# A change to a kernel

A Trainium2 kernel in raw Bass. Each change is traced through the code before it is run; then its result is given, and at the end why.

## The inputs

From the reference program:

~~~python
D_MODEL = 1024
BATCH = 1
SEQ = 2048
DEPTH = 1
ATTN_HEADS = 8
KV_HEADS = 2
Q_PER_KV = ATTN_HEADS // KV_HEADS
HEAD_DIM = 64
D_ATTN = ATTN_HEADS * HEAD_DIM
D_KV = KV_HEADS * HEAD_DIM
WINDOW = 128
BLOCK = 128
NUM_BUCKETS = 32
MAX_DISTANCE = 128
D_SSM = 512
SSM_GROUP = 16
N_SSM_GROUPS = D_SSM // SSM_GROUP
SSM_STATE = 64
N_DIRS = 2
N_BRANCHES = 2
EPS = 1e-6
NEG_INF = -1e30
D_IN = D_ATTN + 2 * D_KV + D_ATTN + 2 * D_SSM + N_BRANCHES * D_MODEL
SPLITS = (D_ATTN,
          D_ATTN + D_KV,
          D_ATTN + 2 * D_KV,
          2 * D_ATTN + 2 * D_KV,
          2 * D_ATTN + 2 * D_KV + D_SSM,
          2 * D_ATTN + 2 * D_KV + 2 * D_SSM)
D_MIX = D_MODEL
ATTN_HEADS_2 = 4
QK_NOPE_DIM = 128
QK_ROPE_DIM = 64
QK_HEAD_DIM = QK_NOPE_DIM + QK_ROPE_DIM
V_HEAD_DIM = 128
ATTN_WIDTH = ATTN_HEADS_2 * V_HEAD_DIM
Q_LORA_RANK = 256
KV_LORA_RANK = 128
ROPE_THETA = 10000.0
Q_BLOCK = 128
LRU_WIDTH = D_MIX - ATTN_WIDTH
LRU_HEADS = 4
CONV_WIDTH = 4
LRU_C = 8.0
def setup_inputs(seed=0):
    out = dict(first_inputs(seed))
    for name, value in second_inputs(seed + 1).items():
        if name != "x":
            out[name + "_2"] = value
    return out
def setup_inputs(seed=0):
    import zlib
    import numpy as np
    out = dict(_drawn_inputs(seed))
    spreads = {}
    factors = {'norm_gain': 5.748,
     'b_gate': 8.0,
     'attn_sink': 8.0,
     'ssm_a_re': 64.0,
     'ssm_a_im': 2.793,
     'ssm_log_dt': 2.903,
     'ssm_b_re': 3.746,
     'ssm_b_im': 3.616,
     'ssm_c_re': 3.399,
     'ssm_c_im': 3.391,
     'b_glu': 8.0,
     'norm1_g_2': 3.147,
     'q_a_norm_2': 7.001,
     'kv_a_norm_2': 4.613,
     'q_norm_2': 8.0,
     'k_norm_2': 8.0,
     'lru_ba_2': 28.549,
     'lru_bx_2': 20.953,
     'attn_out_norm_2': 11.848,
     'lru_out_norm_2': 11.089,
     'b_router_group_2': 17.292,
     'b_router_expert_2': 20.927,
     'conv_b_2': 2.756,
     'norm2_g_2': 4.729}
    for name, (base, spread) in spreads.items():
        noise = np.random.default_rng([zlib.crc32(name.encode()), seed]).standard_normal(out[name].shape)
        drawn = base * np.exp(spread * noise) if base else spread * noise
        out[name] = __import__('jax').numpy.asarray(drawn.astype(out[name].dtype))
    for name, factor in factors.items():
        out[name] = (out[name] * factor).astype(out[name].dtype)
    return out
~~~

## The kernel

This version passes the check below. Parts that the changes do not touch are left out, as marked.

~~~python
from contextlib import ExitStack
import numpy as np
import concourse.bass as bass
from concourse import mybir
F32 = mybir.dt.float32
I32 = mybir.dt.int32
U32 = mybir.dt.uint32
ALU = mybir.AluOpType
ACT = mybir.ActivationFunctionType
AX = mybir.AxisListType
ADD, SUB, MUL, MAX, MIN = ALU.add, ALU.subtract, ALU.mult, ALU.max, ALU.min
BYP = ALU.bypass
S, D, EPS = 2048, 1024, 1e-6
NT = S // 128
# ... lines 15 to 30 left out
    def inc(self, name, *event, by=1):
        self.count[name] = self.count.get(name, 0) + by
        if event:
            self.value[(name,) + event] = self.count[name]
        return self.sem(name), by
    def dma(self, name, *event):
        return self.inc(name, *event, by=16)
    def at(self, name, *event):
        if any(isinstance(x, int) and x < 0 for x in event):
            return self.sem(name), 0
        return self.sem(name), self.value[(name,) + event] if self.emits else 0
# ... lines 42 to 56 left out
        self.do, self.seen = engine, {}
    def wait_ge(self, sem, value):
        if value > self.seen.get(sem.name, 0):
            self.seen[sem.name] = value
            self.do.wait_ge(sem, value)
def build(nc, T, out):
    ctx = ExitStack()
    with ctx:
        K = Counts(nc, ctx)
        inc, dma, at, last = K.inc, K.dma, K.at, K.last
        arena = ctx.enter_context(nc.sbuf_tensor("arena", [128, 207 * 256], F32))
        pst = ctx.enter_context(nc.psum_tensor("pst", [128, 8, 512], F32))
        def reg(kb, *shape):
            o = int(round(kb * 256))
            n = 1
            for x in shape:
                n *= x
            assert o + n <= 207 * 256, (kb, shape)
            v = arena[:, o:o + n]
            if len(shape) == 2:
                v = v.rearrange("p (a b) -> p a b", a=shape[0])
            if len(shape) == 3:
                v = v.rearrange("p (a b c) -> p a b c", a=shape[0], b=shape[1])
            return v
# ... lines 81 to 94 left out
        def bank(i, n=512):
            return pst[:, i, 0:n]
        def bc(a, dim, shape):
            return a.unsqueeze(dim).to_broadcast(shape)
        def own(e, s):
            e.wait_ge(*last(s))
            return e.do
        def mm(t, o, pairs):
            for i, (l, r) in enumerate(pairs):
                x = t.do.matmul(o, l, r, start=(i == 0), stop=(i == len(pairs) - 1))
            return x
        def trs(t, pairs):
            for o, i in pairs:
                x = t.do.transpose(o, i, ident[0:i.shape[0], 0:i.shape[0]])
            return x
        def acopy(a, o, i, scale=None, bias=None):
            if scale is None and bias is None:
                return a.do.activation(o, i, ACT.Copy)
            return a.do.activation(o, i, ACT.Identity, bias=0.0 if bias is None else bias,
                                   scale=1.0 if scale is None else scale)
# ... lines 115 to 120 left out
        def tt(v, s, o, a, b, op, *event):
            own(v, s).tensor_tensor(o, a, b, op).then_inc(*inc(s, *event))
# ... lines 123 to 126 left out
        def sq_sum(a, s, junk, i, acc, *event):
            own(a, s).activation(junk, i, ACT.Square, accum_out=acc).then_inc(*inc(s, *event))
        SM = 192
        ident = reg(SM, 128)
        ones = reg(SM + 0.5, 128)
# ... lines 132 to 140 left out
        ss = cols[:, 16:32]
# ... lines 142 to 152 left out
        def po_const(p):
            p.do.memset(ident, 0.0).then_inc(*inc("const_po", "ident0"))
            p.do.memset(tri, 1.0).then_inc(*inc("const_po", "tri0"))
            p.do.memset(ones, 1.0).then_inc(*inc("const_po", "ones"))
# ... lines 157 to 172 left out
        def ac_norm(a):
            for j in range(4):
                a.wait_ge(*at(f"ld_x{j}", "x", j))
                for i in range(4 * j, 4 * j + 4):
                    jk = 4 + 2 * (i % 2)
                    sq_sum(a, "norm_ac", pst[:, jk:jk + 2, :], X[:, i, :], ss[:, i:i + 1], "sq", i)
                for k in range(0, 8, 2):
                    a.wait_ge(*at("ld_fg", "fgains"))
                    a.wait_ge(*at("norm_pe", "hT", j, k))
                    acopy(a, hT[:, k, j * 512:(j + 1) * 512], bank(k % 4),
                          scale=fgains[:, k:k + 1]).then_inc(*inc("norm_ac", "hT", j, k))
        def ve_norm(v):
            for j in range(4):
                v.wait_ge(*at("norm_ac", "sq", 4 * j + 3))
                rsqrt(v, "norm_ve", rin[:, 4 * j:4 * j + 4], ss[:, 4 * j:4 * j + 4], 1.0 / D, 4, "rin", j)
# ... lines 188 to 196 left out
        def te_norm(t):
            t.wait_ge(*at("const_po", "ident"))
            for j in range(4):
                t.wait_ge(*at("norm_ve", "xn", 4 * j + 3))
                for k in range(8):
                    b = k % 4
                    t.wait_ge(*(hT_evac(j, k - 4) if k >= 4 else hT_evac(j - 1, k + 4)))
                    trs(t, [(bank(b)[:, u * 128:(u + 1) * 128], X[:, 4 * j + u, k * 128:(k + 1) * 128])
# ... lines 205 to 209 left out
        def te_u(t):
# ... lines 211 to 214 left out
            t.wait_ge(*at("norm_ac", "sq", 15))
            for n in range(16):
# ... lines 217 to 219 left out
                mm(t, bank(b), [(hT[:, k, hf * 1024 + s:hf * 1024 + 1024:8], w3[:, k, :])
# ... lines 221 to 227 left out
            for g in range(0, G, 2):
                b = (g // 2) % 4
                t.wait_ge(*(at("u_ac", "Ug", g - 8) if g >= 8 else hT_evac(3, 4 + b)))
                trs(t, [(bank(b)[:, (2 * u + hf) * 128:(2 * u + hf + 1) * 128], Ust[:, hf, g + u, :])
                        for u in range(2) for hf in range(2)]).then_inc(*inc("u_pe", "Ug", g))
        def ac_u(a):
            for n in range(16):
                hf, s = n // 8, n % 8
                a.wait_ge(*at("u_pe", "Ust", n))
                acopy(a, Ust[:, hf, :, s * 16:s * 16 + 16],
# ... lines 238 to 246 left out
            for g in range(0, G, 2):
                a.wait_ge(*at("u_pe", "Ug", g))
                acopy(a, Ug[:, g:g + 2, :].rearrange("p a b -> p (a b)"),
# ... lines 250 to 257 left out
        def sp_bias(s):
            s.wait_ge(*at("norm_pe", "hT", 3, 7))
            s.do.dma_start(oh[0:33, :], T["onehot"]).then_inc(*dma("ld_par", "oh"))
            s.do.dma_start(tab[0:32, :], T["rel"]).then_inc(*dma("ld_par", "tab"))
            s.do.dma_start(nsk, T["sink"]).then_inc(*dma("ld_par", "nsk"))
# ... lines 263 to 267 left out
        def ve_bias(v):
            v.wait_ge(*at("norm_pe", "hT", 3, 7))
            v.do.memset(tab[32:33, :], -BIG).then_inc(*inc("bias_ve", "tab"))
            v.wait_ge(*at("ld_par", "nsk"))
            v.do.tensor_scalar(nsk, nsk, -1.0, None, MUL).then_inc(*inc("bias_ve", "nsk"))
        def te_bias_row(t):
            t.wait_ge(*at("ld_par", "nsk"))
            t.wait_ge(*at("bias_ve", "tab"))
            mm(t, bank(3)[0:8, :], [(tab[0:33, :], oh[0:33, :])]).then_inc(*inc("bias_pe", "brow"))
        def te_bias(t):
            t.wait_ge(*at("ld_bias", "biasR"))
            t.wait_ge(*at("bias_po", "rid"))
            for h in range(8):
                t.wait_ge(*at("bias_ac", "bias", h - 3))
                mm(t, bank(h % 3)[:, 0:384], [(rid, biasR[:, h, :])]).then_inc(*inc("bias_pe", "bias", h))
# ... lines 283 to 285 left out
        def ac_bias(a):
            for h in range(8):
                a.wait_ge(*at("bias_pe", "bias", h))
                acopy(a, biasB[:, h, :], bank(h % 3)[:, 0:384]).then_inc(*inc("bias_ac", "bias", h))
# ... lines 290 to 304 left out
        P_ = lambda i: prm[:, i, :]
# ... lines 306 to 331 left out
        def ve_prm(v):
# ... lines 333 to 355 left out
            sh, sq = P_(11), P_(12)
            v.wait_ge(*at("prm_ac", "sin4"))
            tt(v, q, s3, sq, sq, MUL)
# ... lines 359 to 365 left out
            abr, abi, wr = P_(16), P_(17), P_(18)
            tt(v, q, abr, ex, cs, MUL)
            tt(v, q, abi, ex, sn, MUL)
            tt(v, q, wr, V, ex, MUL)
            tt(v, q, wr, em, wr, SUB)
# ... lines 371 to 374 left out
            tt(v, q, s1, wr, are, MUL)
# ... lines 376 to 379 left out
            tt(v, q, s2, wr, aim, MUL)
# ... lines 381 to 422 left out
        def te_proj(t, n):
# ... lines 424 to 430 left out
            mm(t, bank(b), pairs).then_inc(*inc("proj_pe", "tile", n))
# ... lines 432 to 503 left out
        def sp_mat(s):
            for q4 in range(8):
                s.wait_ge(*at("prm_ve", "turns"))
                pw_stored(s, q4 - 1)
                s.do.dma_start(BC.rearrange("p a b c -> p (a b c)"), T["bc"][q4]).then_inc(*dma("ld_bc", "bc", q4))
# ... lines 509 to 538 left out
        def ve_lag(v, q4):
            q, o = "lag_ve", Hs[q4 % 2][:, :, 112:128]
            v.wait_ge(*at("ld_sgn", "dcol"))
            tt(v, q, dd, bc(ident[0:16, 0:16], 1, [16, 4, 16]), bc(dcol[0:16, 4 * q4:4 * q4 + 4], 2, [16, 4, 16]), MUL)
# ... lines 543 to 545 left out
        def ve_mat(v):
            q = "mat_ve"
            v.wait_ge(*at("prm_ve", "turns"))
            for q4 in range(8):
                c8_ = slice(8 * q4, 8 * q4 + 8)
                B1, B2, C1, C2 = (BC[:, k, :, :] for k in range(4))
                v.wait_ge(*at("ld_bc", "bc", q4))
# ... lines 553 to 556 left out
                cr, ci = bc(coef[:, 0, c8_], 2, [128, 8, 16]), bc(coef[:, 1, c8_], 2, [128, 8, 16])
# ... lines 558 to 568 left out
                for d in range(2):
# ... lines 570 to 577 left out
                    tt(v, q, x_, bc(ai, 3, sh_), bc(b2[:, ld, :], 2, sh_), MUL)
                    tt(v, q, o, bc(ar, 3, sh_), bc(b1[:, ld, :], 2, sh_), MUL)
# ... lines 580 to 584 left out
                    ar, ai = bc(ar, 3, sh_), bc(ai, 3, sh_)
                    k1, k2 = bc(C1[:, ld, :], 2, sh_), bc(C2[:, ld, :], 2, sh_)
# ... lines 587 to 597 left out
        def po_rot(p):
            q = "rot_po"
            p.wait_ge(*at("prm_ve", "turns"))
            for q2 in range(16):
# ... lines 602 to 605 left out
                for j in range(8):
                    n = 1 << j
                    uc = bc(Uj[:, 0, j, cl], 2, [128, 4, n])
                    us = bc(Uj[:, 1, j, cl], 2, [128, 4, n])
# ... lines 610 to 653 left out
        def te_s5_first(t, g):
# ... lines 655 to 658 left out
            trs(t, [(bank(1)[:, d * 128:(d + 1) * 128], BA[:, d, :]) for d in range(2)]
# ... lines 660 to 664 left out
        def ac_s5_first(a, g):
# ... lines 666 to 669 left out
            acopy(a, BPT[g % 2].rearrange("p d n -> p (d n)"), bank(1)[:, 0:256]).then_inc(*inc("s5_ac", "bp", g))
# ... lines 671 to 698 left out
        def ve_s5_gates(v, g):
# ... lines 700 to 703 left out
            for d in range(2):
                o = Gs[:, :, 0, 1:257] if d == 0 else Gs[:, :, 1, 255::-1]
                v.do.tensor_tensor(o, bc(Wst[:, d, :], 1, [128, 2, 256]), e[:, :, d, :], MUL
# ... lines 707 to 709 left out
        def te_s5_out(t, g):
# ... lines 711 to 714 left out
            mm(t, y_bank(g), [(Mq[g // 4 % 2][:, g % 4, :], Ug[:, g, :])] +
# ... lines 716 to 733 left out
        def late_tiles():
            made, acc, n = [], 0.0, PRE2
            for _ in range(4 * G + 1):
# ... lines 737 to 743 left out
                made.append(now)
            made[-1] += range(n, 16 * len(PARTS))
            return made
# ... lines 747 to 860 left out
        def te_glu(t):
# ... lines 862 to 864 left out
            for n in range(16):
# ... lines 866 to 872 left out
                mm(t, bank(4 + c), [(w3[:, k, m * 128:(m + 1) * 128], flat2(yT[k][:, 2 * c:2 * c + 2, :]))
# ... lines 874 to 913 left out
        def te_qkv(t):
# ... lines 915 to 917 left out
            for n in range(24):
# ... lines 919 to 923 left out
                if n < 16:
                    x = mm(t, qkv_bank(n), [(wq[:, k, m * 128:(m + 1) * 128], hT[:, k, us]) for k in range(8)])
                elif n < 20:
                    x = mm(t, qkv_bank(n), [(wkv_[:, k, 0:128], hT[:, k, us]) for k in range(8)])
                else:
                    for i in range(4 * u, 4 * u + 4):
                        x = mm(t, qkv_bank(n)[:, i % 4 * 128:(i % 4 + 1) * 128],
# ... lines 931 to 942 left out
        def ac_qkv(a):
            ac_mod(a)
            glu_done(a)
            for n in range(0, 24, 2):
# ... lines 947 to 950 left out
                acopy(a, o, i, scale=scale).then_inc(*inc("qkv_ac", "tile", n))
# ... lines 952 to 970 left out
        def sp_mod(s):
            glu_done(s)
            s.do.dma_start(ccol[:, 0:8], T["c"]).then_inc(*dma("ld_par", "c"))
# ... lines 974 to 981 left out
        def ac_mod(a):
            a.wait_ge(*at("ld_par", "c"))
# ... lines 984 to 1002 left out
        def te_mod(t, c):
# ... lines 1004 to 1006 left out
            if c // 2 in (2, 5):
                mm(t, bank(7), [(ones, m_)]).then_inc(*inc("mod_pe", "strip", c))
            else:
                for m in range(4):
                    x = t.do.matmul(bank(7)[:, m:m + 1], m_[:, m * 128:(m + 1) * 128], ones[:, 0:1], start=True,
# ... lines 1012 to 1104 left out
        def te_win_turn(t, j, u):
# ... lines 1106 to 1110 left out
            trs(t, [(bank(4 + x % 2)[:, i * 128:(i + 1) * 128], Pb[j % 4][:, i, u * 128:(u + 1) * 128])
                    for i in range(4)]).then_inc(*inc("win_pe", "PT", x))
        def any_win_turn(e, j, u):
# ... lines 1114 to 1120 left out
            else:
                acopy(e, PT[x % 4], bank(4 + x % 2)).then_inc(*inc("win_ac", "PT", x))
# ... lines 1123 to 1230 left out
        def te_br(t):
            win_done(t)
            for d in range(8):
                t.wait_ge(*at(f"ld_w{d % 2}", "w_br", d))
                for u in range(4):
                    us = slice(u * 512, (u + 1) * 512)
                    t.wait_ge(*(at("br_ve", "m1", d - 1, u) if d else br_bank_free(2 * u)))
                    mm(t, bank(2 * u), [(BW[d % 2][:, k, :], attnT[:, k, us]) for k in range(4)]
                       ).then_inc(*inc("br_pe", "attn", d, u))
                    t.wait_ge(*(at("br_ve", "m2", d - 1, u) if d else br_bank_free(2 * u + 1)))
                    mm(t, bank(2 * u + 1), [(BW[d % 2][:, 4 + k, :], ssmT[k][:, us]) for k in range(4)]
# ... lines 1242 to 1264 left out
        junk4 = reg(188, 1024)
        ss2, rin2 = cols[:, 144:160], cols[:, 160:176]
        WO = [reg(128, 8, 512), reg(144, 8, 512)]
        def h1_evac(i, hb):
            return at("out_ac" if hb else "out_ve", "h1", i, hb)
# ... lines 1270 to 1282 left out
        def te_out(t):
            br_done(t)
            for i in range(NT):
                for c in range(2):
# ... lines 1287 to 1289 left out
                    mm(t, bank(b), [(mgT(k)[:, i * 128:(i + 1) * 128], WO[c][:, k, :]) for k in range(8)]
# ... lines 1291 to 1293 left out
        def te_out_turn(t, j):
            t.wait_ge(*at("out_ve", "hn", j))
            for hb in range(2):
                b = 4 + 2 * (j % 2) + hb
                t.wait_ge(*h1_evac(j - 2, hb))
                trs(t, [(bank(b)[:, u * 128:(u + 1) * 128], hn[j % 2][:, (4 * hb + u) * 128:(4 * hb + u + 1) * 128])
                        for u in range(4)]).then_inc(*inc("out_pe", "h1", j, hb))
        def ve_out(v):
            q = "out_ve"
            br_done(v)
            for i in range(NT + 2):
# ... lines 1305 to 1321 left out
                if i < NT:
                    v.wait_ge(*at("out_ac", "ss", i))
                    rsqrt(v, q, rin[:, i:i + 1], ss[:, i:i + 1], 1.0 / D, 1)
# ... lines 1325 to 1332 left out
        def ac_out(a):
            q = "out_ac"
            br_done(a)
            for i in range(NT + 2):
                if i < NT:
                    a.wait_ge(*at("out_ve", "x1", i, 1))
                    sq_sum(a, q, junk4, x1[i % 2], ss[:, i:i + 1], "ss", i)
                if i >= 2:
# ... lines 1341 to 1343 left out
                    for u in range(4):
                        k = 4 + u
                        acopy(a, h1T(k)[:, j * 128:(j + 1) * 128], bank(5 + 2 * (j % 2))[:, u * 128:(u + 1) * 128],
                              scale=modc[:, 8 + k:9 + k], bias=modc[:, k:k + 1]
                              ).then_inc(*inc(q, *(["h1", j, 1] if u == 3 else [])))
                if i < NT:
                    a.wait_ge(*at("out_ve", "x2", i))
                    sq_sum(a, q, junk4, x1[i % 2], ss2[:, i:i + 1], "ss2", i)
        def h1_done(e):
            for hb in range(2):
                e.wait_ge(*h1_evac(NT - 1, hb))
# ... lines 1355 to 1423 left out
        def te_ll_project(t, n, g):
            hd, u = n // 4, n % 4
            t.wait_ge(*at(f"ld_w{hd % 2}", "w_lx", hd))
            for hb in range(2):
                t.wait_ge(*h1_evac(4 * u + 3, hb))
            t.wait_ge(*(at("ll_ac", "gl" if g else "xl", n - 1) if n else at("out_ve", "x1", NT - 2, g)))
            mm(t, bank(g), [(LX[hd % 2][:, k, 128 * g:128 * g + 128], h1T(k)[:, part(n)]) for k in range(8)]
               ).then_inc(*inc("ll_pe", "gl" if g else "xl", n))
        def te_ll_gates(t, n):
# ... lines 1433 to 1435 left out
            for g in range(2):
                t.wait_ge(*(at("ll_ac", "i" if g else "r", n - 1) if n else at("out_ve", "x1", NT - 1, g)))
                mm(t, bank(2 + g), [(lw[:, g, hd, :], xc[n % 2])]).then_inc(*inc("ll_pe", "i" if g else "r", n))
        def te_ll_sums(t, n):
            t.wait_ge(*at("ll_ac", "sq", n))
            t.wait_ge(*h1_evac(NT - 1, 1))
            for i in range(4):
                c = 4 * n + i
                x = t.do.matmul(bank(7)[:, c:c + 1], sqd[:, i * 128:(i + 1) * 128], ones[:, 0:1], start=True, stop=True)
            x.then_inc(*inc("ll_pe", "sums", n))
        def te_ll_lat(t, i):
            t.wait_ge(*at("ld_lat", "w_lat"))
            for hb in range(2):
                t.wait_ge(*h1_evac(i, hb))
            t.wait_ge(*(at("ll_ve", "raw", i - 2) if i >= 2 else h1_evac(NT - 2, i)))
            mm(t, bank(4 + i % 2)[:, 0:448], [(h1T(k)[:, i * 128:(i + 1) * 128], WL[:, k, :]) for k in range(8)]
# ... lines 1452 to 1458 left out
        def te_ll_turn(t, x):
# ... lines 1460 to 1462 left out
            trs(t, [(bank(6)[:, u * 128:(u + 1) * 128], LAT[:, (4 * j + u) % 8, m * 128:(m + 1) * 128])
                    for u in range(4)]).then_inc(*inc("ll_pe", "T", x))
        def any_ll_turn(e, x):
# ... lines 1466 to 1470 left out
            else:
                e.wait_ge(*at("ll_ve", "cos"))
                acopy(e, o, bank(6), scale=fgains[:, 16 + m:17 + m]).then_inc(*inc("ll_ac", "T", x))
# ... lines 1474 to 1491 left out
        def ac_ll_gates(a, n):
# ... lines 1493 to 1502 left out
            a.do.activation(mu, aa, ACT.Square).then_inc(*inc(q, "a2", n))
        def ac_ll(a):
# ... lines 1505 to 1507 left out
            for n in range(LJ + 1):
# ... lines 1509 to 1512 left out
                if n < LJ:
                    a.wait_ge(*at("ll_pe", "xl", n))
                    a.wait_ge(*at("ll_ve", "conv", n - 1))
                    acopy(a, xls[n % 2][:, 3:515], bank(0)).then_inc(*inc(q, "xl", n))
# ... lines 1517 to 1519 left out
                if n < LJ:
# ... lines 1521 to 1523 left out
                    a.wait_ge(*at(q, "sq", n - 3))
                    a.do.activation(gls[n % 3], bank(1), ACT.Gelu_apprx_tanh).then_inc(*inc(q, "gl", n))
                if n >= 1:
                    a.wait_ge(*at("ll_ve", "out", n - 1))
                    a.wait_ge(*at("ll_pe", "sums", n - 2))
                    a.do.activation(sqd, gls[(n - 1) % 3], ACT.Square).then_inc(*inc(q, "sq", n - 1))
# ... lines 1530 to 1538 left out
                if n < LJ:
                    a.wait_ge(*at("ll_ve", "raw", n))
                    c = n // 4 * 8 + n % 4
                    own(a, q).activation(ljunk, LAT[:, n % 8, 0:256], ACT.Square, scale=1.0 / 16,
                                         accum_out=ls[:, c:c + 1]).then_inc(*inc(q))
                    own(a, q).activation(ljunk[:, 0:128], LAT[:, n % 8, 256:384], ACT.Square, scale=128.0 ** -0.5,
# ... lines 1545 to 1630 left out
        def ve_ll_rope(v, j):
# ... lines 1632 to 1638 left out
            tt(v, q, kr4, kr4, bc(gkr, 1, [128, 4, 64]), MUL)
# ... lines 1640 to 1645 left out
        def ve_ll(v):
# ... lines 1647 to 1649 left out
            for n in range(LJ + 1):
# ... lines 1651 to 1666 left out
                if n == 2:
                    v.wait_ge(*at("ld_rope", "posc"))
                    own(v, q).tensor_copy(posf, posi).then_inc(*inc(q))
                    tt(v, q, an_, bc(posf, 2, [128, 16, 32]), bc(invf, 1, [128, 16, 32]), MUL)
# ... lines 1671 to 1687 left out
        def ve_ll_sums(v):
            v.wait_ge(*at("ll_pe", "sums", LJ - 1))
            own(v, "ll_ve").tensor_copy(lsq, bank(7)[:, 0:64]).then_inc(*inc("ll_ve", "sums"))
# ... lines 1691 to 1698 left out
        qn, kn = reg(64, 4, S), reg(0, 4, S)
# ... lines 1700 to 1711 left out
        def te_qk_project(t, i):
# ... lines 1713 to 1715 left out
            for c in range(2):
                t.wait_ge(*(at("qk_ve", "q", i - 1, c) if i else at("ll_ac", "gl", LJ - 1)))
                mm(t, bank(c)[:, 0:384], [(qlT[:, k, tk_], wqb[:, k, c * 384:(c + 1) * 384]) for k in range(2)]
                   ).then_inc(*inc("qk_pe", "q", i, c))
            for c in range(2):
                t.wait_ge(*(at("qk_ve", "v" if c else "k", i - 1) if i else at("ll_ac", "i", LJ - 1)))
                mm(t, bank(2 + c), [(kvT[:, tk_], wkv[:, c * 512:(c + 1) * 512])]).then_inc(*inc("qk_pe", "kv", i, c))
        def te_qk_turn(t, i):
            t.wait_ge(*at("qk_ve", "kt", i))
            t.wait_ge(*(at("qk_ac", "qn", i - 1) if i else at("ll_ve", "raw", NT - 1)))
            trs(t, [(bank(4)[:, h * 128:(h + 1) * 128], qt[:, 4 * (i % 2) + h, 0:128]) for h in range(4)]
                ).then_inc(*inc("qk_pe", "qn", i))
            t.wait_ge(*at("qk_ac", "kn", i - 1))
            trs(t, [(bank(6)[:, h * 128:(h + 1) * 128], kt[:, 4 * (i % 2) + h, :]) for h in range(4)]
                ).then_inc(*inc("qk_pe", "kn", i))
        def te_qk_rotated(t, i):
            t.wait_ge(*at("qk_po", "rq", i))
            t.wait_ge(*(at("qk_ve", "rT", i - 2) if i >= 2 else at("ll_ve", "sums")))
            trs(t, [(bank(5 + 2 * (i % 2))[:, c * 128:(c + 1) * 128], rq[:, i % 2, c * 128:(c + 1) * 128])
# ... lines 1735 to 1745 left out
        def ve_qk_evac(v, i):
            v.wait_ge(*at("qk_pe", "qn", i - 2))
# ... lines 1748 to 1761 left out
        def ve_qk_norm(v, i):
# ... lines 1763 to 1766 left out
            v.do.tensor_tensor(qt[:, half(i), :], qt[:, half(i), :], bc(r10[:, c:c + 4], 2, [128, 4, 192]), MUL
                               ).then_inc(*inc(q, "qt", i))
            v.do.tensor_tensor(kt[:, half(i), :], kt[:, half(i), :], bc(r10[:, c + 4:c + 8], 2, [128, 4, 128]), MUL
                               ).then_inc(*inc(q, "kt", i))
        def ve_qk_rotated(v, i):
            tk_ = slice(i * 128, (i + 1) * 128)
            b6 = bank(5 + 2 * (i % 2)).rearrange("p (a b) -> p a b", a=4)
            v.wait_ge(*at("qk_pe", "r", i))
            v.do.tensor_copy(kr_[:, :, tk_], b6[:, 2:4, :]).then_inc(*inc("qk_ve"))
            v.do.tensor_copy(qr[:, :, tk_], b6[:, 0:2, :]).then_inc(*inc("qk_ve", "rT", i))
# ... lines 1777 to 1789 left out
        def ac_qk_squares(a, i):
            q, c0 = "qk_ac", 8 * (i % 2)
            for h in range(8):
# ... lines 1793 to 1796 left out
                a.do.activation(junk[h % 2][:, 0:n], src, ACT.Square, accum_out=s10[:, c0 + h:c0 + h + 1]
# ... lines 1798 to 1805 left out
        def ac_qk_out(a, i):
            tk_ = slice(i * 128, (i + 1) * 128)
            a.wait_ge(*at("prm_ve", "qk_gain"))
            a.wait_ge(*at("qk_pe", "qn", i))
            acopy(a, qn[:, :, tk_], bank(4).rearrange("p (a b) -> p a b", a=4), scale=fgains[:, 19:20]
                  ).then_inc(*inc("qk_ac", "qn", i))
            a.wait_ge(*at("qk_pe", "kn", i))
            acopy(a, kn[:, :, tk_], bank(6).rearrange("p (a b) -> p a b", a=4), scale=fgains[:, 20:21]
# ... lines 1814 to 1823 left out
        def po_qk(p):
# ... lines 1825 to 1830 left out
            for i in range(NT):
                u, c = i % 2, 8 * (i % 2)
                p.wait_ge(*at("qk_ve", "qt", i))
                tt(p, q, qt[:, half(i), 128:192], qt[:, half(i), 128:192], bc(gqr, 1, [128, 4, 64]), MUL)
                s4, c4 = bc(sn_[:, i, :], 1, [128, 4, 32]), bc(cs_[:, i, :], 1, [128, 4, 32])
                xa, xb = qt[:, half(i), 128:160], qt[:, half(i), 160:192]
                own(p, q)
                p.do.tensor_tensor(rt[:, 0, :, 0:32], xa, s4, MUL).then_inc(*inc(q))
                p.do.tensor_tensor(rt[:, 0, :, 32:64], xb, s4, MUL).then_inc(*inc(q))
# ... lines 1840 to 1847 left out
                p.do.tensor_tensor(rqv[:, u, 1, :, :], bc(KR[:, i, :], 1, [128, 4, 64]),
                                   bc(r10[:, c + 4:c + 8], 2, [128, 4, 64]), MUL).then_inc(*inc(q, "rq", i))
# ... lines 1850 to 1920 left out
        def te_mla_score(t, n):
# ... lines 1922 to 1928 left out
            for x in range(2):
                t.do.matmul(o[x], qn[:, 2 * hp + x, tk_], kn[:, 2 * hp + x, ks], start=True, stop=False)
# ... lines 1931 to 1934 left out
        def ve_mla_score(v, n):
# ... lines 1936 to 1939 left out
            if c == i // 4:
                db = two[:, :, i % 4 * 128:i % 4 * 128 + 128]
                v.wait_ge(*at("mla_po", "cm"))
                v.do.tensor_tensor(db, db, bc(cm, 1, [128, 2, 128]), ADD).then_inc(*inc("mla_ve"))
# ... lines 1944 to 1948 left out
            if ends_row(n) and c:
# ... lines 1950 to 1953 left out
                tt(v, q, ff[:, r % 4, :, 0:c + 1], m, bc(mrow[:, r % 4, :], 2, [128, 2, c + 1]), SUB, "gap", r)
# ... lines 1955 to 1969 left out
        def ve_mla_factor(v, r):
# ... lines 1971 to 1983 left out
            tt(v, q, f, f, bc(d, 2, [128, 2, c]), MUL, "f", r)
        def te_mla_turn(t, n):
# ... lines 1986 to 1997 left out
            trs(t, pairs).then_inc(*inc("mla_pe", "PT", n))
        def any_mla_turn(e, n):
# ... lines 2000 to 2004 left out
            copy = vcopy if n % 2 else acopy
# ... lines 2006 to 2021 left out
        def any_mla_out(e, g, x):
            hp, p = MJOBS[g]
            e.wait_ge(*at("mla_pe", "PV", TURN_AT[g, x, p]))
            o, i = qn[:, 2 * hp + x, p * 256:p * 256 + 256], bank(6 + x)[:, 0:256]
            if x:
                acopy(e, o, i).then_inc(*inc("mla_ac", "O", g))
# ... lines 2028 to 2088 left out
            c, k = n // 8, n % 8
            v.wait_ge(*at(f"ld_w{c}", "w_out2"))
            w = WO2[c][:, k, :]
            v.do.scalar_tensor_tensor(out=w, in0=w, scalar=fgains[:, 21 + k:22 + k],
                                      in1=gate1[:, c * 512:c * 512 + 512], op0=MUL, op1=MUL
                                      ).then_inc(*inc("mix_ve", "w", c, k))
        x3 = [reg(40, 1024), reg(44, 1024)]
# ... lines 2096 to 2107 stand in the diff
            s.do.dma_start(wr.rearrange("p a b -> p (a b)"), T["w_rt"]).then_inc(*dma("ld_par", "w_rt"))
            s.do.dma_start(brb, T["b_rt"]).then_inc(*dma("ld_par", "b_rt"))
            for i in range(NT):
                s.wait_ge(*at("o2_ve", "x3", i - 2, 1))
                s.wait_ge(*at(f"st_x2{i % 2}", "x2", i))
                s.do.dma_start(xt2[i % 2], x2d[i]).then_inc(*dma(f"ld_xt{i % 2}", "x2", i))
                if i >= 1:
                    sp_o2_store(s, i - 1)
            sp_o2_store(s, NT - 1)
        def sp_o2_store(s, i):
            s.wait_ge(*at("o2_ve", "x3", i, 1))
            s.do.dma_start(out[i * 128:(i + 1) * 128, :], x3t(i)).then_inc(*dma(f"st_out{i % 2}", "x3", i))
            s.wait_ge(*at("o2_ve", "xn", i))
            s.do.dma_start(h2d[i * 128:(i + 1) * 128, :], xn[i % 2]).then_inc(*dma(f"st_h2{i % 2}", "h2", i))
# ... lines 2122 to 2133 stand in the diff
                        t.wait_ge(*at("mix_ve", "w", c, 7))
                        t.wait_ge(*at("o2_ve", "x3", i - 1, c))
                        mm(t, bank(2 * c), [(qn[:, k, tk_], WO2[c][:, k, :]) for k in range(4)])
                    t.wait_ge(*at("ld_mL", "mL", 3))
                    for c in range(2):
                        mm(t, bank(2 * c + 1), [(mL[k][:, tk_], WO2[c][:, 4 + k, :]) for k in range(4)]
                           ).then_inc(*inc("o2_pe", "x3", i, c))
                    if i == 0:
# ... lines 2142 to 2147 stand in the diff
                    for hb in range(2):
                        t.wait_ge(*at("o2_ac", "xnT", j - 1, hb))
# ... lines 2150 to 2164 stand in the diff
            own(v, q).tensor_copy(oss[:, four], bank(7)[:, four]).then_inc(*inc(q, "sums", b))
            rsqrt(v, q, orr[:, four], oss[:, four], 1.0 / 512, 4, "ra", b)
        def ve_o2(v):
# ... lines 2168 to 2174 stand in the diff
                        v.wait_ge(*at("o2_ac", "ss", i - 2))
                    for c in range(2):
                        sl_ = slice(c * 512, (c + 1) * 512)
                        x_ = x3t(i)[:, sl_]
                        v.wait_ge(*at("o2_pe", "x3", i, c))
                        v.wait_ge(*at(f"ld_xt{i % 2}", "x2", i))
                        v.do.scalar_tensor_tensor(out=x_, in0=bank(2 * c + 1), scalar=lsq[:, 16 + i:17 + i],
                                                  in1=xt2[i % 2][:, sl_], op0=MUL, op1=ADD).then_inc(*inc(q))
                        v.wait_ge(*at(q, "ra", i // 4))
                        stt(v, q, x_, bank(2 * c), orr[:, i:i + 1], x_, MUL, ADD, "x3", i, c)
                    v.wait_ge(*at("o2_ac", "ss", i))
                    rsqrt(v, q, rin[:, i:i + 1], ss[:, i:i + 1], 1.0 / D, 1)
                    v.wait_ge(*at("o2_pe", "xnT", i - 2, 1))
                    v.wait_ge(*at(f"st_h2{i % 2}", "h2", i - 2))
# ... lines 2189 to 2236 stand in the diff
        e8_ = reg(97.5, 16, 8)
        em_ = reg(98, 16, 8)
        ei = reg(98.5, 16, 8)
        gid = reg(99, 16)
        t16, u16 = reg(99.25, 16), reg(99.5, 16)
        gp = reg(99.75, 16)
# ... lines 2243 to 2271 left out
        def po_rt(p):
            mla_done(p)
            p.wait_ge(*at("mla_pe", "PV", len(TURNS) - 1))
            p.do.iota(io128, [[1, 128]], base=0, channel_multiplier=0, allow_small_or_imprecise_dtypes=True
                      ).then_inc(*inc("rt_po"))
            p.do.iota(tokS, [[128, 16]], base=-S, channel_multiplier=1, allow_small_or_imprecise_dtypes=True
                      ).then_inc(*inc("rt_po"))
# ... lines 2279 to 2285 stand in the diff
            t.wait_ge(*at("o2_ve", "sums", min(3, b + 2)))
            t.wait_ge(*at("rt_ve", "row", b - 1))
            t.do.matmul(bank(7)[:, 128:256], tri, both[:, batch(b), :].rearrange("p a b -> p (a b)"), start=True,
                        stop=False)
            t.do.matmul(bank(7)[:, 128:256], ones, cum[:, batch(b), :].rearrange("p a b -> p (a b)"), start=False,
# ... lines 2291 to 2297 stand in the diff
            trs(t, [(bank(6)[0:1, 0:128], bcol[:, 1:2])]).then_inc(*inc("rt_pe", "bE"))
            t.wait_ge(*at("o2_ac", "xnT", NT - 1, 1))
            for n in range(32):
                k, i = n // 16, n % 16
                t.wait_ge(*at("rt_ve", "Rv", k))
                x = t.do.matmul(bank(4)[:, 0:128], OHr[:, k, i, :], Rv[:, n, :, :].rearrange("p a b -> p (a b)"),
                                start=(n == 0), stop=(n == 31))
            x.then_inc(*inc("rt_pe", "idT"))
        def ac_rt(a, b):
            a.wait_ge(*at("rt_ve", "sc16", b))
            a.do.activation(sc16[:, batch(b), :], sc16[:, batch(b), :], ACT.Exp).then_inc(*inc("rt_ac"))
            a.wait_ge(*at("rt_ve", "gap", b))
# ... lines 2310 to 2316 stand in the diff
                own(v, q).memset(g8, -3.0e38).then_inc(*inc(q))
                own(v, q).memset(cum[:, 0:1, :], 0.0).then_inc(*inc(q))
            own(v, q).tensor_copy(g8[:, f, 0:4], lg[:, f, 0:4]).then_inc(*inc(q, "g8", b))
            v.wait_ge(*at(q, "g8", b))
            for i in range(4 * b, 4 * b + 4):
                v.do.max(gm[:, i, :], g8[:, i, :]).then_inc(*inc(q))
            for i in range(4 * b, 4 * b + 4):
                own(v, q).max_index(gi[:, i, :].bitcast(U32), gm[:, i, :], g8[:, i, :]).then_inc(*inc(q))
            tt(v, q, sc16[:, f, :], lg[:, f, 0:4], bc(gm[:, f, 0], 2, [128, 4, 4]), SUB, "sc16", b)
            own(v, q).tensor_copy(gid[:, f], gi[:, f, 0].bitcast(U32)).then_inc(*inc(q))
            tt(v, q, gh, bc(gid[:, f], 2, [128, 4, 4]), bc(io128[:, 0:4], 1, [128, 4, 4]), ALU.is_equal)
            tt(v, q, ge, lg[:, f, 4:36].rearrange("p t (g e) -> p t g e", g=4), bc(gh, 3, [128, 4, 4, 8]), MUL)
# ... lines 2329 to 2340 left out
            tt(v, q, OH[:, :, f, :], bc(eid[:, :, f], 3, [128, 2, 4, 32]),
               bc(bc(io128[:, 0:32], 1, [128, 4, 32]), 1, [128, 2, 4, 32]), ALU.is_equal)
# ... lines 2343 to 2345 left out
        def ve_rt_weights(v, b):
            q, f = "rt_ve", batch(b)
            v.wait_ge(*at("rt_ac", "exp", b))
            own(v, q).tensor_reduce(gp[:, f], sc16[:, f, :], AX.X, ADD).then_inc(*inc(q))
            ts(v, q, u16[:, f], t16[:, f], 1.0, None, ADD, BYP)
            tt(v, q, u16[:, f], u16[:, f], gp[:, f], MUL)
            own(v, q).reciprocal(tw[:, 0, f], u16[:, f]).then_inc(*inc(q))
            tt(v, q, tw[:, 1, f], tw[:, 0, f], t16[:, f], MUL, "tw", b)
        def ve_rt_rows(v, b):
# ... lines 2355 to 2363 left out
            tt(v, q, tv[:, :, f], bc(tokS[:, f], 1, [128, 2, 4]), row[:, :, f], SUB, "row", b)
# ... lines 2365 to 2369 left out
        def ve_rt(v):
# ... lines 2371 to 2389 left out
            ve_rt_weights(v, 3)
# ... lines 2391 to 2393 left out
            tt(v, q, w32, oh, bc(pst_, 1, [128, 32, 32]), MUL)
            own(v, q).tensor_reduce(flat(rank), w32, AX.X, ADD).then_inc(*inc(q))
            tt(v, q, blk, blk, rank, ADD)
            for k in range(2):
                kk = slice(16 * k, 16 * k + 16)
                tt(v, q, big[:, kk, :], bc(blk[:, k, :], 2, [128, 16, 64]), bc(io128[:, 0:64], 1, [128, 16, 64]),
                   ALU.is_equal)
                tt(v, q, Rv[:, kk, 0, :], big[:, kk, :], bc(tv[:, k, :], 2, [128, 16, 64]), MUL)
                tt(v, q, Rv[:, kk, 1, :], big[:, kk, :], bc(tw[:, k, :], 2, [128, 16, 64]), MUL, "Rv", k)
# ... lines 2403 to 2406 left out
        def rt_done(e):
            e.wait_ge(*at("rt_ve", "idT"))
            e.wait_ge(*at("o2_ac", "xnT", NT - 1, 1))
# ... lines 2410 to 2434 left out
        def te_moe_turn(t, b):
            t.wait_ge(*at(f"moe_xr{b % 3}", "xr", b))
            for hb in range(2):
                t.wait_ge(*at("moe_ac", "xT", b - 1, hb))
                trs(t, [(bank(hb)[:, u * 128:(u + 1) * 128], xr[b % 3][:, (4 * hb + u) * 128:(4 * hb + u + 1) * 128])
                        for u in range(4)]).then_inc(*inc("moe_pe", "turn", b, hb))
        def ac_moe_turn(a, b):
            a.wait_ge(*at("moe_pe", "up", b - 2))
            for hb in range(2):
                a.wait_ge(*at("moe_pe", "turn", b, hb))
                for u in range(4):
                    k = 4 * hb + u
                    acopy(a, xT[b % 2][:, k, :], bank(hb)[:, u * 128:(u + 1) * 128], scale=modc[:, 24 + k:25 + k],
                          bias=modc[:, 16 + k:17 + k]
                          ).then_inc(*inc("moe_ac", *(["xT", b, hb] if u == 3 else [])))
        def te_moe_up(t, b):
# ... lines 2451 to 2454 left out
            mm(t, bank(2 + b % 2), [(xT[b % 2][:, k, :], w3[:, k, :]) for k in range(8)]
# ... lines 2456 to 2468 left out
        def te_moe_hidden(t, b):
            t.wait_ge(*at("moe_ve", "hid", b))
            t.wait_ge(*at("moe_ve", "hT", b - 1))
            trs(t, [(bank(4)[:, u * 128:(u + 1) * 128], hh[b % 2][:, u * 128:(u + 1) * 128]) for u in range(2)]
                ).then_inc(*inc("moe_pe", "hT", b))
        def te_moe_down(t, b):
            w3 = WX[b % 3][:, 4096:6144].rearrange("p (k n) -> p k n", k=2)
            t.wait_ge(*at("moe_ve", "hT", b))
            for c in range(2):
                t.wait_ge(*at("moe_ve", "y", b - 1, c))
                mm(t, bank(5 + c), [(hTt[b % 2][:, k, :], w3[:, k, c * 512:(c + 1) * 512]) for k in range(2)]
# ... lines 2480 to 2651 left out
def lay(x, norm_gain, w_in, b_gate, attn_sink, rel_bias_table, ssm_a_re, ssm_a_im, ssm_log_dt, ssm_b_re, ssm_b_im,
# ... lines 2653 to 2698 left out
    o["bc"] = np.stack([st(B[0], B[1]), st(B[1], B[0]), st(C[0], C[1]), st(C[1], C[0])], 2)
    o["bc"] = o["bc"].reshape(8, 4, 128, 4, 32).transpose(0, 2, 3, 1, 4).reshape(8, 128, 512)
# ... lines 2701 to 2735 left out
    o["b_rt"] = rep(np.concatenate([b_router_group_2[0], b_router_expert_2[0]]))
# ... lines 2737 to 2752 left out
~~~

## The check

Each version is built for the chip and then run in the instruction-level simulator with its race detector on. The run must end, and the outputs must be finite and agree with the reference within bounds. A version can fail by a data race, a semaphore race, a deadlock, NaN or inf, wrong values, a read of memory that it has not written, or a refusal by the build. The simulator fills memory that was never written with NaN and refuses most reads of bytes that still belong to an earlier tile. The race detector takes semaphore waits and drains, with what follows from them, as order. Queue order serves between TensorE's matmuls and transposes, except in the row-tile case below; on another engine it does not order a compute instruction's write after an earlier compute instruction's read, whatever the distance. It also counts as data races, when nothing orders them, two engines on one PSUM bank and 32-partition quadrant, reads included; two matmuls from different row tiles of one tiling mode into one bank and quadrant; and two Pool instructions in which different Q7 cores both read or both write the same 16 partitions, the cores being counted from each operand's start partition. A wait on an engine's compute instruction covers its earlier compute instructions. Most reads of SBUF or PSUM bytes last written under another tensor's name are refused, padding included.

## Change 1, to the kernel above

~~~diff
--- before.py
+++ after.py
@@ -2096,12 +2096,14 @@
         x3t = lambda i: x3[i % 2]
         xt2 = [reg(160, 1024), reg(164, 1024)]
         xn = [reg(168 + 4 * i, 1024) for i in range(2)]
-        xnT = [reg(120 + 4 * i, 8, 128) for i in range(2)]
+        xnT4 = [reg(120, 4, 512), reg(56, 4, 512)]
+        LT = reg(118, 512)
+        sq1 = [reg(188 + 0.5 * i, 128) for i in range(4)]
         wr = reg(184, 8, 36)
         brb = reg(185.25, 36)
         lg = reg(185.5, 16, 36)
-        junk4 = reg(188, 1024)
-        sqb = [reg(48 + 2 * i, 4, 128) for i in range(4)]
+        sqb = [reg(48 + 2 * i, 4, 128) for i in range(2)]
+        junk5 = reg(52, 1024)
         orr, oss = cols[:, 64:80], cols[:, 48:64]
         def sp_o2(s):
             mla_done(s)
@@ -2122,12 +2124,38 @@
         def te_o2_sums(t, b):
             t.wait_ge(*at("rt_ve", "row", b - 3))
             for i in range(4 * b, 4 * b + 4):
-                t.wait_ge(*at("o2_ac", "sq", i))
-                x = mm(t, bank(7)[:, i:i + 1], [(sqb[i % 4][:, k, :], ones[:, 0:1]) for k in range(4)])
+                t.wait_ge(*at("o2_po", "sq", i))
+                x = t.do.matmul(bank(7)[:, i:i + 1], sq1[i % 4], ones[:, 0:1], start=True, stop=True)
             x.then_inc(*inc("o2_pe", "sums", b))
+        def te_o2_logits(t, b):
+            t.wait_ge(*at("o2_ac", "xnT", 4 * b + 3, 1))
+            t.wait_ge(*at("ld_par", "b_rt"))
+            t.wait_ge(*at("o2_ve", "lg", b - 1))
+            for k in range(8):
+                o = t.do.matmul(bank(6)[64 * (k % 2):64 * (k % 2) + 36, :], wr[:, k, :], xnT4[k // 4][:, k % 4, :],
+                                start=(k < 2), stop=(k >= 6))
+            o.then_inc(*inc("o2_pe", "logits", b))
+        def te_o2_logits_turn(t, b):
+            t.wait_ge(*at("o2_ac", "LT", b))
+            trs(t, [(bank(6)[:, u * 128:(u + 1) * 128], LT[:, u * 128:(u + 1) * 128]) for u in range(4)]
+                ).then_inc(*inc("o2_pe", "lg", b))
+        def ac_o2_logits(a, b):
+            q = "o2_ac"
+            a.wait_ge(*at("o2_pe", "logits", b))
+            a.wait_ge(*at("rt_po", "made"))
+            a.wait_ge(*at("o2_pe", "lg", b - 1))
+            acopy(a, LT[0:36, :], bank(6)[0:36, :]).then_inc(*inc(q))
+            acopy(a, LT[64:100, :], bank(6)[64:100, :]).then_inc(*inc(q, "LT", b))
+        def ve_o2_logits(v, b):
+            q = "o2_ve"
+            b6, o = bank(6).rearrange("p (a n) -> p a n", a=4), lg[:, 4 * b:4 * b + 4, :]
+            v.wait_ge(*at("o2_pe", "lg", b))
+            v.wait_ge(*at("ld_par", "b_rt"))
+            tt(v, q, o, b6[:, :, 0:36], bc(brb, 1, [128, 4, 36]), ADD)
+            tt(v, q, o, o, b6[:, :, 64:100], ADD, "lg", b)
         def te_o2(t):
             mla_done(t)
-            for i in range(NT + 2):
+            for i in range(NT + 3):
                 if i < NT:
                     tk_ = slice(i * 128, (i + 1) * 128)
                     for c in range(2):
@@ -2142,6 +2170,10 @@
                         te_o2_sums(t, 0)
                     if i % 4 == 2 and i < 12:
                         te_o2_sums(t, i // 4 + 1)
+                if i in (5, 9, 13, 17):
+                    te_o2_logits(t, i // 4 - 1)
+                if i in (6, 10, 14, 18):
+                    te_o2_logits_turn(t, i // 4 - 1)
                 if 1 <= i <= NT:
                     j = i - 1
                     t.wait_ge(*at("o2_ve", "xn", j))
@@ -2150,15 +2182,8 @@
                         trs(t, [(bank(4 + hb)[:, u * 128:(u + 1) * 128],
                                  xn[j % 2][:, (4 * hb + u) * 128:(4 * hb + u + 1) * 128]) for u in range(4)]
                             ).then_inc(*inc("o2_pe", "xnT", j, hb))
-                if i >= 2:
-                    j = i - 2
-                    t.wait_ge(*at("o2_ac", "xnT", j, 1))
-                    t.wait_ge(*at("ld_par", "b_rt"))
-                    t.wait_ge(*at("o2_ve", "lg", j - 1))
-                    mm(t, bank(6)[:, 0:36], [(xnT[j % 2][:, k, :], wr[:, k, :]) for k in range(8)]
-                       ).then_inc(*inc("o2_pe", "lg", j))
-                if i in (7, 11, 15):
-                    te_rt_ranks(t, i // 4 - 1)
+                if i in (8, 12, 16):
+                    te_rt_ranks(t, i // 4 - 2)
         def ve_o2_sums(v, b):
             q, four = "o2_ve", slice(4 * b, 4 * b + 4)
             v.wait_ge(*at("o2_pe", "sums", b))
@@ -2168,7 +2193,7 @@
             q = "o2_ve"
             mla_done(v)
             ve_o2_sums(v, 0)
-            for i in range(NT + 2):
+            for i in range(NT + 3):
                 if i < NT:
                     if i >= 2:
                         v.wait_ge(*at(f"st_out{i % 2}", "x3", i - 2))
@@ -2189,48 +2214,55 @@
                     ts(v, q, xn[i % 2], x3t(i), rin[:, i:i + 1], None, MUL, BYP, "xn", i)
                     if i % 4 == 2 and i < 12:
                         ve_o2_sums(v, i // 4 + 1)
-                if i >= 2:
-                    j = i - 2
-                    v.wait_ge(*at("o2_pe", "lg", j))
-                    v.wait_ge(*at("ld_par", "b_rt"))
-                    v.do.tensor_tensor(lg[:, j, :], bank(6)[:, 0:36], brb, ADD).then_inc(*inc(q, "lg", j))
-                if i in (5, 9, 13, 17):
+                if i in (6, 10, 14, 18):
+                    ve_o2_logits(v, i // 4 - 1)
                     ve_rt_pick(v, i // 4 - 1)
-                if i in (7, 11, 15):
-                    ve_rt_weights(v, i // 4 - 1)
                 if i in (8, 12, 16):
+                    ve_rt_weights(v, i // 4 - 2)
+                if i in (9, 13, 17):
                     ve_rt_rows(v, i // 4 - 2)
         def ac_o2_squares(a, b):
             for i in range(4 * b, 4 * b + 4):
-                if b:
-                    a.wait_ge(*at("o2_pe", "sums", b - 1))
-                a.do.activation(sqb[i % 4], qn[:, :, i * 128:(i + 1) * 128], ACT.Square).then_inc(*inc("o2_ac", "sq", i))
+                a.wait_ge(*at("o2_po", "sq", i - 2))
+                a.do.activation(sqb[i % 2], qn[:, :, i * 128:(i + 1) * 128], ACT.Square).then_inc(*inc("o2_ac", "sq", i))
+        def po_o2(p):
+            q = "o2_po"
+            for i in range(NT):
+                p.wait_ge(*at("o2_ac", "sq", i))
+                p.wait_ge(*at("o2_pe", "sums", i // 4 - 1))
+                s4, o = sqb[i % 2], sq1[i % 4]
+                p.do.tensor_tensor(s4[:, 0:2, :], s4[:, 0:2, :], s4[:, 2:4, :], ADD).then_inc(*inc(q))
+                own(p, q).tensor_tensor(o, s4[:, 0, :], s4[:, 1, :], ADD).then_inc(*inc(q, "sq", i))
         def ac_o2(a):
             q = "o2_ac"
             mla_done(a)
             a.wait_ge(*at("mla_pe", "PV", len(TURNS) - 1))
             ac_o2_squares(a, 0)
-            for i in range(NT + 1):
+            for i in range(NT + 2):
                 if i % 4 == 1 and i < 12:
                     ac_o2_squares(a, i // 4 + 1)
-                if i in (6, 10, 14):
+                if i in (7, 11, 15):
                     ac_rt(a, i // 4 - 1)
+                if i == 17:
+                    ac_o2_logits(a, 3)
                 if i < NT:
                     a.wait_ge(*at("o2_ve", "x3", i, 1))
-                    sq_sum(a, q, junk4, x3t(i), ss[:, i:i + 1], "ss", i)
-                if i >= 1:
+                    sq_sum(a, q, junk5, x3t(i), ss[:, i:i + 1], "ss", i)
+                if i in (5, 9, 13):
+                    ac_o2_logits(a, i // 4 - 1)
+                if 1 <= i <= NT:
                     j = i - 1
-                    a.wait_ge(*at("o2_pe", "lg", j - 2))
+                    a.wait_ge(*at("o2_pe", "logits", j // 4 - 1))
                     for hb in range(2):
                         a.wait_ge(*at("o2_pe", "xnT", j, hb))
                         for u in range(4):
                             k = 4 * hb + u
-                            acopy(a, xnT[j % 2][:, k, :], bank(4 + hb)[:, u * 128:(u + 1) * 128],
+                            acopy(a, xnT4[hb][:, u, j % 4 * 128:j % 4 * 128 + 128], bank(4 + hb)[:, u * 128:(u + 1) * 128],
                                   scale=modc[:, 24 + k:25 + k], bias=modc[:, 16 + k:17 + k]
                                   ).then_inc(*inc(q, *(["xnT", j, hb] if u == 3 else [])))
         def o2_done(e):
-            e.wait_ge(*at("o2_pe", "lg", NT - 1))
-            e.wait_ge(*at("o2_ve", "lg", NT - 1))
+            e.wait_ge(*at("o2_pe", "lg", 3))
+            e.wait_ge(*at("o2_ve", "lg", 3))
         g8 = reg(96, 16, 8)
         gm = reg(96.5, 16, 8)
         gi = reg(97, 16, 8)
@@ -2279,7 +2311,9 @@
             p.do.iota(bcol[:, 0:1], [[0, 1]], base=0, channel_multiplier=128, allow_small_or_imprecise_dtypes=True
                       ).then_inc(*inc("rt_po"))
             p.do.iota(rowS, [[0, 1]], base=S, channel_multiplier=1, allow_small_or_imprecise_dtypes=True
-                      ).then_inc(*inc("rt_po", "made"))
+                      ).then_inc(*inc("rt_po"))
+            p.do.memset(LT, 0.0).then_inc(*inc("rt_po", "made"))
+            po_o2(p)
         def te_rt_ranks(t, b):
             t.wait_ge(*at("rt_ve", "cum", b))
             t.wait_ge(*at("const_po", "tri"))
@@ -2291,7 +2325,7 @@
                         stop=True).then_inc(*inc("rt_pe", "ranks", b))
         def te_rt(t):
             t.wait_ge(*at("rt_ve", "cum", 3))
-            t.wait_ge(*at("o2_ve", "lg", NT - 1))
+            t.wait_ge(*at("o2_ve", "lg", 3))
             t.do.matmul(bank(6)[:, 0:32], ones, cum[:, 16, :], start=True, stop=True).then_inc(*inc("rt_pe", "count"))
             te_rt_ranks(t, 3)
             t.wait_ge(*at("rt_ve", "owner"))
@@ -2310,7 +2344,7 @@
             a.do.activation(t16[:, batch(b)], t16[:, batch(b)], ACT.Exp).then_inc(*inc("rt_ac", "exp", b))
         def ve_rt_pick(v, b):
             q, f = "rt_ve", batch(b)
-            o2_ready = at("o2_ve", "lg", 4 * b + 3)
+            o2_ready = at("o2_ve", "lg", b)
             v.wait_ge(*at("rt_po", "made"))
             v.wait_ge(*o2_ready)
             if b == 0:
~~~

### Trace

1. The hunks in order:
- Regions: xnT4 at KB 120–128 and 56–64, LT at 118–120, sq1 at 188–190, sqb cut to 48–52, junk5 at 52–56.
- te_o2_sums: one matmul per tile, reading sq1 after "o2_po". New te/ac/ve logits helpers use bank 6 in batches of four tiles. The TE loop runs to NT+3.
- The TE loop places logits at 5, 9, 13, 17, turns at 6, 10, 14, 18 and ranks at 8, 12, 16. The per-tile logits go.
- DVE: logits and pick at 6, 10, 14, 18; weights at 8, 12, 16; rows at 9, 13, 17.
- ACT squares use two slots; the new po_o2 folds them; ac_o2 runs 18 trips with new waits; o2_done uses index 3.
- Pool: LT memset now carries "made", then po_o2. te_rt and ve_rt_pick take batch indices.

2. Layout. `reg(120, 4, 512)` is 8 KiB and ends at 128; `reg(56, 4, 512)` ends at 64, where `qn = reg(64, 4, S)` begins. LT is 2 KiB, ending where xnT4[0] starts. Four sq1 tiles of 512 bytes end at 190. sqb ends at 52, and junk5 fills 52–56. No printed live tile of this phase overlaps these. What else the omitted lines put at 56–64 and 118–120 is not shown. Every name is a view of one tensor, `arena`, so the tensor-name rule is not involved.

3. Squares pipeline: do ACT, Pool and TE wait in a ring? ACT squares 0 and 1 wait for nothing from Pool; square 2 waits `at("o2_po", "sq", i - 2)`, which is Pool 0. Pool 0–3 need sums(-1), value 0, so they finish, and sums(0) runs at TE trip 0. ACT trip 1 issues squares 4–7; square 7 needs Pool 5, which needs sums(0). Sums(1) at TE trip 2 needs Pool 7. ACT trip 5 issues 8–11; Pool 8 needs sums(1). ACT trip 9 issues 12–15; Pool 12 needs sums(2), from TE trip 6. No ring.

4. Squares memory. Pool's first add changes `s4[:, 0:2, :]` in place at the same addresses. The second goes through `own(p, q)`, so its read follows the first add's completion. ACT rewrites sqb[i%2] only after Pool's second add for i-2, and Pool waits for that new square, so Pool's next in-place write follows its earlier read. sq1[i%4] is rewritten after `at("o2_pe", "sums", i // 4 - 1)`, the last reader. All operands start at partition 0 on all partitions, so each Q7 core keeps its own 16. Operands are SBUF, legal for GpSimd. The two adds sum four k slices, and one matmul with ones sums partitions: the same value.

5. Logits matmuls. Stationary `wr[:, k, :]` is [128,36], moving is [128,512], and output rows are 36 starting at 0 or 64, with 512 fp32, exactly one bank. Do the two interleaved groups clear each other's bits? The Trainium skill's PSUM page makes the cleared zero region the written quadrants: 36 columns from 0 cover quadrants 0–1, from 64 quadrants 2–3. `start=(k < 2)` therefore opens each group once. Start 64 is an allowed column position. All matmuls contract 128 rows, so there is no second row tile. Wr is loaded under the b_rt wait.

6. LT. ACT copies rows 0:36 and 64:100; no unwritten PSUM row is read. Remaining rows come from `p.do.memset(LT, 0.0)`, and ACT waits "made", so the full 128-row transposes read written bytes. ACT's rewrite waits for turn b-1. After transpose u, columns u*128+0:36 and +64:100 hold even and odd halves. DVE reads them with one PSUM operand in each add, `b6[:, :, 0:36]` with brb and then o with `b6[:, :, 64:100]`. The second add passes through own. The bias is added once.

7. Bank 6 sharing. TE writes logits b, ACT waits "logits", TE's turn waits `at("o2_ac", "LT", b)`, DVE waits "lg" b, and the next logits wait `at("o2_ve", "lg", b - 1)`. te_rt's count waits for lg 3. No two engines touch the bank unordered.

8. Loop order, batch 0. ACT trip 4 writes xnT 3. TE trip 5 waits `"xnT", 4 * b + 3, 1` = 3 and issues logits(0) before its transpose of tile 4. ACT trip 5 runs squares(2), ss 5, logits(0), then tile 4's evacuation, which waits logits 4//4-1 = 0. TE trip 6 issues x3 6, sums(2) and the turn; ACT trip 5 satisfies LT 0 and square 11. DVE trip 6 takes sums(2), logits and pick(0). ACT trip 7 does ac_rt(0); DVE trip 8 does weights(0). TE trip 8 does ranks(0); its cum 0 must be produced in pick's unprinted tail or before, since the printed weights helper has no cum. DVE trip 9 does rows(0).

9. Middle: could sums(3) at TE trip 10 block? It waits row 0, made at DVE trip 9 from ranks(0), and DVE trip 9 needs only TE trips up to 9. Logits(1) at TE 9 need xnT 7 from ACT 8 and lg 0 from DVE 6. Bank 7 stays ordered: ranks(0) wait sums(2), sums(3) wait row 0, ranks(1) at TE 12 wait sums(3) and row 0.

10. Last: ACT trip 16 evacuates tile 15. TE trip 17 issues logits(3), ACT trip 17 copies LT, TE trip 18 turns, DVE trip 18 does logits(3) and pick(3). Indices: 17//4-1 = 3, 18//4-1 = 3, 16//4-2 = 2, 17//4-2 = 2. Rows(2) on DVE 17 follow ranks(2) on TE 16, which need cum 2 from pick(2) at DVE 14 and row 1 from DVE 13. ac_rt(2) at ACT 15 follows pick(2), and weights(2) come at DVE 16. te_rt's ranks(3) wait row 2. Every batch is visited once.

11. xnT4 contents: ACT writes k = 4*hb+u to xnT4[hb][:, u, j%4 slice]; TE reads `xnT4[k // 4][:, k % 4, :]`. The slice order j%4 equals transpose index u and lg row 4b+u. Reuse waits logits of the previous batch. Correct indexing.

12. Removed waits: the per-tile "lg" waits guarded xnT slots and bank 6; steps 7 and 11 show replacements. The old sums wait on sqb moved to Pool for sq1. Printed uses of lg indices are all converted, and `"xnT", NT - 1, 1` still exists. junk4 remains the earlier `reg(188, 1024)`, with no printed use in this phase.

13. No fault is found. The riskiest new access is the split logits group in bank 6 followed by the in-bank transpose; `t.wait_ge(*at("o2_ac", "LT", b))` closes it, with the quadrant rule. The remaining uncertainty is unprinted tenants of 56–64 and 118–120, and the changed summation order of logits before expert selection. The forecast is a pass.

Verdict before the run: it passes the check (chance of passing: 82 in 100).

### Result

The version passed the check. It also gave the right result on a Trainium2 chip.

## Why change 1 passed

A near version failed with a data race:

~~~text
RaceCondition: Single-core race (core 0)
READ(arena) without proper synchronization with prior op WRITE(arena) which is Activation instruction #686, but this READ is only synchronized with Activation instructions through #681.
Prior Instruction I-18491 : ACT Activation wait:S[s_out_ac]>=33 out=[dt.float32@arena_set+13312:[[52992, 128], [1, 1024]], dt.float32@arena_set+52374:[[52992, 128], [1, 1]]] in=[dt.float32@arena_set+44032:[[52992, 128], [1, 1024]], 0, 1, 0] func=ActivationFunctionType.Square  update:S[s_out_ac]++1
[cut]
~~~

From that version to this one:

~~~diff
--- before.py
+++ after.py
@@ -2104,5 +2104,5 @@
         lg = reg(185.5, 16, 36)
         sqb = [reg(48 + 2 * i, 4, 128) for i in range(2)]
-        junk4 = reg(52, 1024)
+        junk5 = reg(52, 1024)
         orr, oss = cols[:, 64:80], cols[:, 48:64]
         def sp_o2(s):
@@ -2248,5 +2248,5 @@
                 if i < NT:
                     a.wait_ge(*at("o2_ve", "x3", i, 1))
-                    sq_sum(a, q, junk4, x3t(i), ss[:, i:i + 1], "ss", i)
+                    sq_sum(a, q, junk5, x3t(i), ss[:, i:i + 1], "ss", i)
                 if i in (5, 9, 13):
                     ac_o2_logits(a, i // 4 - 1)
~~~

Every helper sits inside `build`, and `ac_out` takes `junk4` from that scope only when it runs. A second `junk4 = ...` later in `build` therefore moves the buffer for `ac_out` too, if the helpers run after all definitions. In the passing kernel this was harmless, because both assignments were `reg(188, 1024)`.

The near version made the second one `junk4 = reg(52, 1024)`. Its message shows the effect. The prior write is an Activation Square that waits on `s_out_ac` and updates it, so it belongs to `ac_out`, where `q = "out_ac"`. Its 1024-element output starts at 13312 = 52 × 256: the new scratch, used in the earlier phase. There a reader of the arena was ordered only through Activation instruction #681, not #686. The message as printed does not name the reader.

Here `junk5 = reg(52, 1024)` with `sq_sum(a, q, junk5, x3t(i), ...)` leaves `junk4` at 188 for `ac_out` and uses KB 52–56 only in `ac_o2`. There `mla_done(a)` and the "PV" wait stand before the first square. The deciding rule is Python's late lookup of a closed-over name, which comes from the code; the message confirms the address and the semaphore.

The trace in hindsight. The forecast was right. Step 12 came nearest to the cause: "junk4 remains the earlier `reg(188, 1024)`" is true only because the new buffer has its own name; the step did not say that reusing the name would move the scratch of `ac_out`. Step 13 ranked the bank 6 group as riskiest instead. Step 2 left the unprinted tenants of KB 56–64 and 118–120 open, and step 13 also left the summation order before expert selection open; the passing run settles both for the tested inputs. Step 8 rested on pick's left-out tail for cum 0.

To carry over. When a change moves a scratch buffer by reassigning a name in a scope shared by nested helpers, find every helper that uses that name, including those of earlier phases, and check the address each will see when it runs.
